# A change to a kernel

A Trainium2 kernel in Tile. Each change is traced through the code before it is run; then its result is given, and at the end why.

## The reference

~~~python
import jax, jax.numpy as jnp
from jax import lax
import numpy as np
D_MODEL = 1024
BATCH = 1
SEQ = 2048
DEPTH = 1
D_MIX = D_MODEL
D_MLSTM = D_MIX // 2
D_POOL = D_MIX - D_MLSTM
N_MLSTM_HEADS = 4
HEAD_DIM = D_MLSTM // N_MLSTM_HEADS
POOL_WINDOWS = (2, 4, 8, 16)
N_POOL_GROUPS = len(POOL_WINDOWS)
POOL_GROUP_DIM = D_POOL // N_POOL_GROUPS
N_DIRS = 2
N_GATE_COLS = N_DIRS * 2 * N_MLSTM_HEADS
D_IN_PROJ = 4 * D_MLSTM + N_GATE_COLS + D_POOL
D_FF = 4 * D_MODEL
CHUNK = 128
EPS = 1e-6
kernel_name = "hybrid_mlstm_pool_adaln_encoder"
def _rmsnorm(x, g):
    xf = x.astype(jnp.float32)
    y = xf * lax.rsqrt(jnp.mean(xf * xf, axis=-1, keepdims=True) + EPS)
    return (y * g.astype(jnp.float32)).astype(x.dtype)
def _modulate(h, shift, scale):
    return h * (1 + scale[:, None, :]) + shift[:, None, :]
def _mlstm_scan(q, k, v, log_i, log_f):
    B, H, S, Dh = q.shape
    nc = S // CHUNK
    def to_chunks(a):
        a = a.reshape((B, H, nc, CHUNK) + a.shape[3:])
        return jnp.moveaxis(a, 2, 0)
    xs = (to_chunks(q), to_chunks(k), to_chunks(v), to_chunks(log_f), to_chunks(log_i))
    tril = jnp.tril(jnp.ones((CHUNK, CHUNK), dtype=bool))
    def step(carry, inp):
        C, n, m = carry
        q_c, k_c, v_c, lf, li = inp
        b = jnp.cumsum(lf, axis=-1)
        d = b[..., :, None] - b[..., None, :] + li[..., None, :]
        d = jnp.where(tril, d, -jnp.inf)
        inter = b + m[..., None]
        m_t = jnp.maximum(inter, jnp.max(d, axis=-1))
        w = jnp.exp(d - m_t[..., None])
        a = jnp.exp(inter - m_t)
        s = jnp.einsum('bhtd,bhsd->bhts', q_c, k_c) * w
        num = (jnp.einsum('bhts,bhse->bhte', s, v_c)
               + a[..., None] * jnp.einsum('bhtd,bhde->bhte', q_c, C))
        den = jnp.sum(s, axis=-1) + a * jnp.einsum('bhtd,bhd->bht', q_c, n)
        h = num / jnp.maximum(jnp.abs(den), jnp.exp(-m_t))[..., None]
        b_last = b[..., -1]
        g = b_last[..., None] - b + li
        m_new = jnp.maximum(b_last + m, jnp.max(g, axis=-1))
        decay = jnp.exp(b_last + m - m_new)
        wk = jnp.exp(g - m_new[..., None])
        C_new = decay[..., None, None] * C + jnp.einsum('bhs,bhsd,bhse->bhde', wk, k_c, v_c)
        n_new = decay[..., None] * n + jnp.einsum('bhs,bhsd->bhd', wk, k_c)
        return (C_new, n_new, m_new), h
    init = (jnp.zeros((B, H, Dh, Dh), jnp.float32),
            jnp.zeros((B, H, Dh), jnp.float32),
            jnp.zeros((B, H), jnp.float32))
    _, hs = lax.scan(step, init, xs)
    return jnp.moveaxis(hs, 0, 2).reshape(B, H, S, Dh)
def _multiscale_pool(u, w_pool, pool_scale):
    B, S, _ = u.shape
    uf = u.astype(jnp.float32).reshape(B, S, N_POOL_GROUPS, POOL_GROUP_DIM)
    prefix = jnp.concatenate([jnp.zeros_like(uf[:, :1]), jnp.cumsum(uf, axis=1)], axis=1)
    t = jnp.arange(S)
    means = []
    for gi, win in enumerate(POOL_WINDOWS):
        lo = jnp.clip(t - win // 2, 0, S)
        hi = jnp.clip(t + win // 2, 0, S)
        p = prefix[:, :, gi]
        cnt = (hi - lo).astype(jnp.float32)
        means.append((p[:, hi] - p[:, lo]) / cnt[None, :, None])
    pooled = jnp.stack(means, axis=2)
    mixed = (pooled - uf).astype(u.dtype)
    y = jnp.einsum('bsgc,gce->bsge', mixed, w_pool).reshape(B, S, D_POOL)
    return y * pool_scale
def _mixer(h, w_in, b_igate, b_fgate, g_head, w_pool, pool_scale, w_out):
    B, S, _ = h.shape
    H = N_MLSTM_HEADS
    proj = jnp.einsum('bsd,dp->bsp', h, w_in)
    cuts = [D_MLSTM, 2 * D_MLSTM, 3 * D_MLSTM, 4 * D_MLSTM, 4 * D_MLSTM + N_GATE_COLS]
    q, k, v, o, gates, u = jnp.split(proj, cuts, axis=-1)
    def heads(a):
        return a.reshape(B, S, H, HEAD_DIM).transpose(0, 2, 1, 3).astype(jnp.float32)
    qh = heads(q) * (HEAD_DIM ** -0.5)
    kh = heads(k)
    vh = heads(v)
    gates = gates.astype(jnp.float32).reshape(B, S, N_DIRS, 2, H).transpose(2, 3, 0, 4, 1)
    log_i = gates[:, 0] + b_igate.astype(jnp.float32)[:, None, :, None]
    log_f = jax.nn.log_sigmoid(gates[:, 1] + b_fgate.astype(jnp.float32)[:, None, :, None])
    def flip(a):
        return jnp.flip(a, axis=2)
    h_fwd = _mlstm_scan(qh, kh, vh, log_i[0], log_f[0])
    h_bwd = flip(_mlstm_scan(flip(qh), flip(kh), flip(vh), flip(log_i[1]), flip(log_f[1])))
    hm = h_fwd + h_bwd
    hm = hm * lax.rsqrt(jnp.mean(hm * hm, axis=-1, keepdims=True) + EPS)
    hm = hm * g_head.astype(jnp.float32).reshape(H, 1, HEAD_DIM)
    hm = hm.transpose(0, 2, 1, 3).reshape(B, S, D_MLSTM)
    y_a = (jax.nn.sigmoid(o.astype(jnp.float32)) * hm).astype(h.dtype)
    y_b = _multiscale_pool(u, w_pool, pool_scale)
    y = jnp.concatenate([y_a, y_b], axis=-1)
    return jnp.einsum('bsm,md->bsd', y, w_out)
def setup_inputs(seed: int = 0) -> dict:
    key = jax.random.key(seed)
    ks = jax.random.split(key, 17)
    f32 = jnp.float32
    H = N_MLSTM_HEADS
    def nrm(k, shape, scale):
        return jax.random.normal(k, shape, f32) * scale
    x = nrm(ks[0], (BATCH, SEQ, D_MODEL), 1.0)
    c = nrm(ks[1], (BATCH, D_MODEL), 1.0)
    w_ada = nrm(ks[2], (DEPTH, D_MODEL, 6 * D_MODEL), D_MODEL ** -0.5)
    b_ada = nrm(ks[3], (DEPTH, 6 * D_MODEL), 0.02)
    g_mix = 1.0 + nrm(ks[4], (DEPTH, D_MODEL), 0.05)
    w_in = nrm(ks[5], (DEPTH, D_MODEL, D_IN_PROJ), D_MODEL ** -0.5)
    b_igate = nrm(ks[6], (DEPTH, N_DIRS, H), 0.1)
    b_fgate = (jnp.broadcast_to(jnp.linspace(3.0, 6.0, H, dtype=f32), (DEPTH, N_DIRS, H))
               + nrm(ks[7], (DEPTH, N_DIRS, H), 0.1))
    g_head = 1.0 + nrm(ks[8], (DEPTH, D_MLSTM), 0.05)
    w_pool = nrm(ks[9], (DEPTH, N_POOL_GROUPS, POOL_GROUP_DIM, POOL_GROUP_DIM), POOL_GROUP_DIM ** -0.5)
    pool_scale = 1.0 + nrm(ks[10], (DEPTH, D_POOL), 0.1)
    w_out = nrm(ks[11], (DEPTH, D_MIX, D_MODEL), D_MIX ** -0.5)
    g_ffn = 1.0 + nrm(ks[12], (DEPTH, D_MODEL), 0.05)
    w_ff1 = nrm(ks[13], (DEPTH, D_MODEL, D_FF), D_MODEL ** -0.5)
    w_ff2 = nrm(ks[14], (DEPTH, D_FF, D_MODEL), D_FF ** -0.5)
    g_final = 1.0 + nrm(ks[15], (D_MODEL,), 0.05)
    return {"x": x, "c": c, "w_ada": w_ada, "b_ada": b_ada, "g_mix": g_mix, "w_in": w_in,
            "b_igate": b_igate, "b_fgate": b_fgate, "g_head": g_head, "w_pool": w_pool,
            "pool_scale": pool_scale, "w_out": w_out, "g_ffn": g_ffn, "w_ff1": w_ff1,
            "w_ff2": w_ff2, "g_final": g_final}
def reference(x, c, w_ada, b_ada, g_mix, w_in, b_igate, b_fgate, g_head, w_pool,
              pool_scale, w_out, g_ffn, w_ff1, w_ff2, g_final):
    c_act = jax.nn.silu(c)
    for l in range(DEPTH):
        mod = c_act @ w_ada[l] + b_ada[l]
        sh1, sc1, gt1, sh2, sc2, gt2 = jnp.split(mod, 6, axis=-1)
        h = _modulate(_rmsnorm(x, g_mix[l]), sh1, sc1)
        x = x + gt1[:, None, :] * _mixer(h, w_in[l], b_igate[l], b_fgate[l], g_head[l],
                                         w_pool[l], pool_scale[l], w_out[l])
        h = _modulate(_rmsnorm(x, g_ffn[l]), sh2, sc2)
        a = jnp.square(jax.nn.relu(jnp.einsum('bsd,df->bsf', h, w_ff1[l])))
        x = x + gt2[:, None, :] * jnp.einsum('bsf,fd->bsd', a, w_ff2[l])
    return _rmsnorm(x, g_final)
_drawn_inputs = setup_inputs
def setup_inputs(seed=0):
    import zlib
    import numpy as np
    out = dict(_drawn_inputs(seed))
    spreads = {}
    factors = {'b_igate': 8.0, 'g_head': 5.602}
    for name, (base, spread) in spreads.items():
        noise = np.random.default_rng([zlib.crc32(name.encode()), seed]).standard_normal(out[name].shape)
        drawn = base * np.exp(spread * noise) if base else spread * noise
        out[name] = __import__('jax').numpy.asarray(drawn.astype(out[name].dtype))
    for name, factor in factors.items():
        out[name] = (out[name] * factor).astype(out[name].dtype)
    return out
~~~

## The kernel

This version passes the check below. Parts that the changes do not touch are left out, as marked.

~~~python
from contextlib import ExitStack
import concourse.bass as bass
import concourse.tile as tile
from concourse import mybir
from concourse.masks import make_identity
from concourse._compat import with_exitstack
F32 = mybir.dt.float32
F32R = mybir.dt.float32r
BF16 = mybir.dt.bfloat16
AF = mybir.ActivationFunctionType
ALU = mybir.AluOpType
PSUM = bass.MemoryType.PSUM
DRAM = bass.MemoryType.DRAM
P = 128
D = 1024
T = 2048
KT = D // P
NT = T // P
NB = T // 512
H = 4
DFF = 4096
NF = DFF // P
EPS = 1e-6
WIN = (2, 4, 8, 16)
NEG = -1.0e30
EVERY = 2
MODS = (range(16, 20), range(20, 28), range(28, 38), range(38, 48))
VG = 272
@with_exitstack
def block_kernel(ctx, tc, x, x_t, cb, w_ada, b_ada, g_mix, g_ffn, g_head, p_scale, w_col, w_vg,
                 w_v2, w_o, w_1, w_2, w_pool, b_gate, edge, g_fin, out):
    nc = tc.nc
# ... lines 33 to 43 stand in the diff
    def evt(name):
        return wp.tile([P, 516], F32, tag="ev", name=name, bufs=3)
    def mm(name):
        return psA.tile([P, 512], F32, tag="mm", name=name)
    def tp(name):
        return psA.tile([P, 512], F32, tag="tp", name=name)
    ident = const.tile([P, P], F32, name="ident")
    make_identity(nc, ident)
    ones = const.tile([P, P], F32, name="ones")
    gp.memset(ones, 1.0)
    mhalf = const.tile([P, 4], F32, name="mhalf")
    gp.memset(mhalf, -0.5)
    def small(name, src, n):
        t = const.tile([P, n], F32, name=name)
        dma(t, src)
        return t
    c_bc = wp.tile([P, D], F32, tag="bc", name="c_bc", bufs=1)
    c_row = raw("c_row")[0:1]
    dma(c_row, cb)
    bada = small("bada", b_ada, 48)
    gmix = small("gmix", g_mix, KT)
    mod = const.tile([P, 48], F32, name="mod")
    s1 = const.tile([P, KT], F32, name="s1")
    s2 = const.tile([P, KT], F32, name="s2")
    G2 = const.tile([P, 2, P], F32, name="G2")
    rstd2 = const.tile([P, NT], F32, name="rstd2")
    def late_consts():
        return (small("gffn", g_ffn, KT), small("ghead", g_head, H), small("pscale", p_scale, 4),
                small("bgate", b_gate, 2))
    qk_d = [[dram.tile([P, 2, 512], F32, name=f"qkd{h}_{b}") for b in range(NB)] for h in range(H)]
    kw_d = [[dram.tile([P, 4, P], F32, name=f"kwd{h}_{b}") for b in range(NB)] for h in range(H)]
    v_d = [dram.tile([H, P, 4, 129], F32, name=f"vd{b}") for b in range(NB)]
    o_d = [dram.tile([P, H, 512], F32, name=f"od{b}") for b in range(NB)]
    hm_d = [dram.tile([P, H, 512], F32, name=f"hmd{b}") for b in range(NB)]
    yb_d = [dram.tile([P, 4, 512], F32, name=f"ybd{b}") for b in range(NB)]
# ... lines 79 to 85 stand in the diff
        dma(w, w_ada[j])
        ve.scalar_tensor_tensor(w, w, 1.0, c_bc, ALU.mult, ALU.mult, accum_out=mod[:, j:j + 1])
        ve.tensor_tensor(mod[:, j:j + 1], mod[:, j:j + 1], bada[:, j:j + 1], ALU.add)
    def rstd_of(dst, ss, n):
        m = dst.shape[1]
        gp.tensor_scalar(dst, ss, 1.0 / n, EPS, ALU.mult, ALU.add)
        gp.tensor_tensor(dst, dst, mhalf[:, :m], ALU.pow)
    Hh, Hl = [None] * NB, [None] * NB
    with tc.tile_pool(name="pv", bufs=1) as pv, tc.tile_pool(name="psV", bufs=2, space=PSUM) as psV:
        sgc = pv.tile([P, D], F32, tag="xt", name="sgc", bufs=4)
        for n in range(2):
            q = slice(512 * n, 512 * n + 512)
            ps = tp(f"c{n}")
            pe.matmul(ps, ones[0:1, :], c_row[:, q], start=True, stop=True)
            sc.activation(sgc[:, q], ps, AF.Sigmoid)
            ve.tensor_tensor(c_bc[:, q], ps, sgc[:, q], ALU.mult)
        def stats(i, t):
            ss = rstd2[:, i:i + 1]
            junk = evt(f"jk{i}").bitcast(BF16)
            sc.activation(junk[:, :D], t, AF.Square, accum_out=ss)
            rstd_of(ss, ss, D)
# ... lines 107 to 113 stand in the diff
                t = pv.tile([P, D], F32, tag="xt", name=f"xt{i}", bufs=4)
                dma(t, x[i * P:(i + 1) * P, :])
                ts.append(t)
            for i in range(4):
                ve.tensor_scalar(ts[i], ts[i], stats(i, ts[i]), None, ALU.mult)
            h_tiles(0)
            return ts
        def later_block(b):
            dg = evt(f"dg{b}")[:, :512].rearrange("p (j n) -> p j n", j=4)
            for j in range(4):
                i = 4 * b + j
                t = raw(f"xs{i}")
                dma(t, x[i * P:(i + 1) * P, :])
                ve.tensor_scalar(dg[:, j], ident, stats(i, t), None, ALU.mult)
            h_tiles(b)
            xk = []
            for q in range(4):
                t = pv.tile([P, 2, 512], F32, tag="xt", name=f"xk{b}_{q}", bufs=4)
                dma(t, x_t[b, 2 * q:2 * q + 2].rearrange("a p n -> p a n"))
# ... lines 133 to 139 left out
        def split_k(b, k, src):
            hf = pv.tile([P, 512], F32, tag="hf", name=f"hf{b}_{k}", bufs=2)
            sc.activation(hf, src, AF.Identity, bias=mod[:, k:k + 1], scale=s1[:, k:k + 1])
            sc.copy(Hh[b][:, k, :], hf)
            ve.tensor_tensor(Hl[b][:, k, :], hf, asf(Hh[b][:, k, :]), ALU.subtract)
# ... lines 145 to 149 left out
        def norm_later(b, rb, xk, k):
            ve.tensor_tensor(xk[k], xk[k], rb, ALU.mult)
            split_k(b, k, xk[k])
        vgh, vgl, v2h, v2l = [], [], [], []
        def vg_weights():
            for p2 in range(KT // 2):
                r = raw(f"vg{p2}", 2 * VG).rearrange("p (a n) -> p a n", a=2)
                dma(r, w_vg[:, 2 * p2:2 * p2 + 2, :])
                hh = pv.tile([P, 2, VG], F32R, name=f"vgh{p2}")
                hl = pv.tile([P, 2, VG], F32R, name=f"vgl{p2}")
                sc.copy(hh, r)
                ve.tensor_tensor(hl, r, asf(hh), ALU.subtract)
                vgh.extend((hh[:, 0], hh[:, 1]))
                vgl.extend((hl[:, 0], hl[:, 1]))
            for p4 in range(KT // 4):
                r = raw(f"v2{p4}").rearrange("p (a n) -> p a n", a=4)
                dma(r, w_v2[:, 4 * p4:4 * p4 + 4, :])
                hh = wp.tile([P, 4, 256], F32R, tag="whi", name=f"v2h{p4}")
                hl = wp.tile([P, 4, 256], F32R, tag="wlo", name=f"v2l{p4}")
                sc.copy(hh, r)
                gp.tensor_tensor(hl, r, asf(hh), ALU.subtract)
                v2h.extend(hh[:, a] for a in range(4))
                v2l.extend(hl[:, a] for a in range(4))
        vacc = {}
        def vg_mm(i, k):
            b, j = divmod(i, 4)
            if k == 0 and i == 2:
                vacc[i] = (mm(f"vgp{i}"), mm(f"v2p{i}"))
            elif k == 0 and i == 3:
                vacc[i] = (tp(f"vgp{i}"), psV.tile([P, 512], F32, tag="v2", name=f"v2p{i}"))
            elif k == 0:
# ... lines 181 to 183 left out
            hh, hl = Hh[b][:, k, j * P:(j + 1) * P], Hl[b][:, k, j * P:(j + 1) * P]
            st, en = k == 0, k == KT - 1
            pe.matmul(pa[:, :VG], hh, vgh[k], start=st, stop=False)
            pe.matmul(pb[:, :256], hh, v2h[k], start=st, stop=False)
            pe.matmul(pa[:, :VG], hh, vgl[k], start=False, stop=False)
            pe.matmul(pb[:, :256], hh, v2l[k], start=False, stop=False)
            pe.matmul(pa[:, :VG], hl, vgh[k], start=False, stop=en)
            pe.matmul(pb[:, :256], hl, v2h[k], start=False, stop=en)
        def vg_out(i):
            b, j = divmod(i, 4)
            pa, pb = vacc.pop(i)
            g = G2.rearrange("p w (d h c) -> p d w h c", d=2, h=H)[:, :, :, :, i]
            ve.tensor_copy(g, pa[:, 0:16].rearrange("p (d w h) -> p d w h", d=2, w=2))
            vt = evt(f"vt{i}").rearrange("p (h e) -> p h e", h=H)
            sc.copy(vt[:, 0:2, 0:P], pa[:, 16:VG].rearrange("p (h e) -> p h e", h=2))
            ve.tensor_copy(vt[:, 2:4, 0:P], pb[:, 0:256].rearrange("p (h e) -> p h e", h=2))
            gp.memset(vt[:, :, P:P + 1], 1.0)
            dma(v_d[b][:, :, j, :].rearrange("h p e -> p h e"), vt)
        for k in range(KT):
            if k % 2 == 0:
                ada = big.tile([P, 4, D], F32, tag="big", name=f"ada_{k}")
# ... lines 205 to 211 left out
            ve.scalar_tensor_tensor(s1[:, k:k + 1], mod[:, 8 + k:9 + k], 1.0, gmix[:, k:k + 1],
                                    ALU.add, ALU.mult)
            norm_first(ts, k)
        for b in range(NB):
            if b + 1 < NB:
                dg, xk = later_block(b + 1)
            for j in range(4):
                for k in range(KT):
                    vg_mm(4 * b + j, k)
                    if j == 0 and k == 5 and b + 1 < NB:
                        rb = rms_rows(b + 1, dg)
                        for q in range(KT):
                            norm_later(b + 1, rb, xk, q)
                vg_out(4 * b + j)
    gstack = ExitStack()
    gc = gstack.enter_context(tc.tile_pool(name="gc", bufs=1))
# ... lines 228 to 231 left out
    def gate_rows(pg):
# ... lines 233 to 235 left out
        ps = tp("gT")
        pe.transpose(ps[:, 0:P], G2[:, 0], ident)
        pe.transpose(ps[:, P:2 * P], G2[:, 1], ident)
        ve.tensor_scalar(li, ps[:, 0:P], bgate[:, 0:1], None, ALU.add)
        ve.tensor_scalar(lf, ps[:, P:2 * P], bgate[:, 1:2], None, ALU.add)
        sc.activation(t0, lf, AF.Abs)
        sc.activation(t0, t0, AF.Exp, scale=-1.0)
        sc.activation(t0, t0, AF.Ln, bias=1.0)
        ve.scalar_tensor_tensor(lf, lf, 0.0, t0, ALU.min, ALU.subtract)
# ... lines 245 to 255 left out
        ps = tp("gL")
# ... lines 257 to 272 left out
        ps = tp("gM")
# ... lines 274 to 287 left out
        sc.activation(a, u, AF.Exp, bias=mp)
# ... lines 289 to 291 left out
        sc.activation(wk, v, AF.Exp, bias=ul)
        sc.activation(m_, m_, AF.Exp, scale=-1.0)
# ... lines 294 to 296 left out
        ps = tp("gC")
# ... lines 298 to 306 left out
        ps = tp("gD")
        pe.matmul(ps[:, 0:P], ones, dd, start=True, stop=True)
        ve.tensor_copy(decb, ps[:, 0:P])
    def col_weights(ci):
        r = raw(f"wr{ci}").rearrange("p (k n) -> p k n", k=KT)
        dma(r, w_col[ci])
        hh = wp.tile([P, KT, P], F32R, tag="whi", name=f"wh{ci}")
        hl = wp.tile([P, KT, P], F32R, tag="wlo", name=f"wl{ci}")
# ... lines 315 to 317 left out
    def col_mm(ci, b, w):
        hh, hl = w
        ps = mm(f"c{ci}_{b}")
# ... lines 321 to 329 left out
    with tc.tile_pool(name="pu", bufs=2) as pu, tc.tile_pool(name="psU", bufs=2, space=PSUM) as psU:
# ... lines 331 to 387 left out
    with tc.tile_pool(name="ps_", bufs=2) as sp, tc.tile_pool(name="psS", bufs=1, space=PSUM) as psS:
# ... lines 389 to 454 left out
        def scan(h, Cb):
            X = {}
            def s0(c):
                b, j = divmod(c, 4)
                if c % 2 == 0:
                    sl = slice(j * P, (j + 2) * P)
                    q2 = sp.tile([P, 2, 2 * P], F32, tag="q2", name=f"q2{h}_{c}")
                    dma(q2, qk_d[h][b][:, :, sl])
                    w2 = sp.tile([P, 2, P], F32, tag="w2", name=f"w2{h}_{c}")
                    dma(w2, kw_d[h][b][:, j:j + 2, :])
                    v2 = sp.tile([P, 2, 129], F32, tag="v2", name=f"v2{h}_{c}")
                    dma(v2, v_d[b][h, :, j:j + 2, :])
                    for a in range(2):
                        t = slice(a * P, (a + 1) * P)
                        X[c + a] = dict(q=q2[:, 0, t], k=q2[:, 1, t], w=w2[:, a], v=v2[:, a])
                ua = sp.tile([P, 2, 2, P], F32, tag="ua", name=f"ua{h}_{c}", bufs=4)
                r0 = h * NT + c
                dma(ua.rearrange("p a d n -> p (a d n)"),
                    ua_d[r0:r0 + 1].rearrange("r a d n -> r (a d n)").broadcast_to([P, 4 * P]))
                X[c].update(W=ua[:, 0], A=ua[:, 1])
            def s1(c):
                x_ = X[c]
                W, A = x_["W"], x_["A"]
                r0 = h * NT + c
                gp.affine_select(W[:, 0], W[:, 0], pattern=[[1, P]], compare_op=ALU.is_ge, fill=NEG,
                                 base=0, channel_multiplier=-1)
                gp.affine_select(W[:, 1], W[:, 1], pattern=[[-1, P]], compare_op=ALU.is_ge, fill=NEG,
                                 base=0, channel_multiplier=1)
                sc.activation(W[:, 0], W[:, 0], AF.Exp, bias=vcol[:, r0:r0 + 1])
                sc.activation(W[:, 1], W[:, 1], AF.Exp, bias=vcol[:, 64 + r0:65 + r0])
                S = psS.tile([P, 512], F32, tag="S", name=f"S{h}_{c}")
                pe.matmul(S[:, 0:P], x_["k"], x_["q"], start=True, stop=True)
                ve.tensor_tensor(W, W, S[:, 0:P].unsqueeze(1).broadcast_to([P, 2, P]), ALU.mult)
                ve.tensor_tensor(A, A, x_["q"].unsqueeze(1).broadcast_to([P, 2, P]), ALU.mult)
            def s2(c):
                x_ = X[c]
                W, A, v = x_["W"], x_["A"], x_["v"]
                a = c % 2
                r0 = h * NT + c
                num = psS.tile([P, 2, 256], F32, tag="num", name=f"n{h}_{c}", bufs=2)
                Cf = X.get("C")
                pe.matmul(num[:, 0, 0:129], W[:, 0], v, start=True, stop=c == 0)
                if c > 0:
                    pe.matmul(num[:, 0, 0:129], A[:, 0], Cf, start=False, stop=True)
                pe.matmul(num[:, 1, 0:129], W[:, 1], v, start=True, stop=c == NT - 1)
                if c < NT - 1:
                    pe.matmul(num[:, 1, 0:129], A[:, 1], Cb[c], start=False, stop=True)
# ... lines 502 to 506 left out
                    else:
                        ve.scalar_tensor_tensor(Cn, Cf, decb[:, r0:r0 + 1], kv, ALU.mult, ALU.add)
# ... lines 509 to 512 left out
                ve.scalar_tensor_tensor(den.unsqueeze(2), num[:, :, P:P + 1], -1.0, den.unsqueeze(2),
                                        ALU.mult, ALU.max)
                ve.reciprocal(den, den)
                if a == 0:
                    X["hm"] = sp.tile([P, 2, P], F32, tag="hm", name=f"hm{h}_{c}", bufs=2)
                    X["ss"] = sp.tile([P, 2], F32, tag="ss", name=f"hss{h}_{c}")
                hm, ss = X["hm"], X["ss"]
                ve.tensor_scalar(hm[:, a], num[:, 0, 0:P], den[:, 0:1], None, ALU.mult)
                ve.scalar_tensor_tensor(hm[:, a], num[:, 1, 0:P], den[:, 1:2], hm[:, a], ALU.mult, ALU.add)
                jk = sp.tile([P, P], BF16, tag="jk", name=f"jk{h}_{c}", bufs=1)
                sc.activation(jk, hm[:, a], AF.Square, accum_out=ss[:, a:a + 1])
                if a == 1:
                    rstd_of(ss, ss, P)
                    ve.tensor_tensor(hm, hm, ss.unsqueeze(2).broadcast_to([P, 2, P]), ALU.mult)
                    X[c]["hm"] = hm
            def s3(c):
                b, j = divmod(c, 4)
# ... lines 530 to 533 left out
                if j == 1:
                    X["e"] = sp.tile([P, 512], F32, tag="hme", name=f"hme{h}_{b}", bufs=1)
                e = X["e"]
                sc.mul(e[:, (j - 1) * P:(j + 1) * P], pt[:, 0:2 * P], ghead[:, h:h + 1])
# ... lines 538 to 541 left out
            yield
            s1(0)
            for c in range(NT + 2):
                if c + 2 < NT:
                    s0(c + 2)
                if c + 1 < NT:
                    s1(c + 1)
                yield
                if c < NT:
                    s2(c)
                yield
                if 2 <= c and c % 2 == 1:
                    s3(c - 2)
                yield
        def o_proj(h):
            w = col_weights(8 + h)
            for b in range(NB):
                ps = yield from col_mm(8 + h, b, w)
                e = evt(f"o{h}_{b}")[:, :512]
                sc.copy(e, ps)
                dma(o_d[b][:, h, :], e)
        def chain(*gs):
            for g in gs:
                yield from g
        Cb = [None] * NT
        for _ in qk_proj(0, Cb):
            pass
        for h in range(H):
            Cn = [None] * NT
            if h + 1 < H:
                fill = qk_proj(h + 1, Cn)
            else:
                fill = chain(*(o_proj(i) for i in range(H)))
            n = 0
            for _ in scan(h, Cb):
                n += 1
                if n % EVERY == 0:
                    next(fill, None)
            if h + 1 == H:
                mt = tp("modT")
                pe.transpose(mt[0:48, 0:P], mod, ident)
                me = evt("modTe")
                sc.copy(me[0:48, 0:P], mt[0:48, 0:P])
                dma(mod_d, me[0:48, 0:P])
                gt1 = wp.tile([P, D], F32, tag="bc", name="gt1", bufs=1)
                dma(gt1, mod_row(16))
            for _ in fill:
# ... lines 589 to 595 stand in the diff
                k = 4 * q + r
                pe.transpose(pt[:, r * P:(r + 1) * P], src[:, k * P:(k + 1) * P], ident)
            hf = evt(f"h2f{i}_{q}")[:, :512]
            for r in range(4):
# ... lines 600 to 613 stand in the diff
            hh = big.tile([P, 4, D], F32R, tag="big", name=f"woh{q}")
            hl = big.tile([P, 4, D], F32R, tag="big", name=f"wol{q}")
            for r in range(4):
                w = raw(f"wo{q}_{r}")
                dma(w, w_o[r] if q == 0 else wo_d[r])
                sc.copy(hh[:, r], w)
                ve.tensor_tensor(hl[:, r], w, asf(hh[:, r]), ALU.subtract)
                woh[4 * q + r], wol[4 * q + r] = hh[:, r], hl[:, r]
        Y, XR = {}, {}
        def y_prep(i):
            b, j = divmod(i, 4)
            sl = slice(j * P, (j + 1) * P)
            yh = po.tile([P, KT, P], F32R, tag="yh", name=f"yh{i}")
            yl = po.tile([P, KT, P], F32R, tag="yl", name=f"yl{i}")
            yb = po.tile([P, 4, P], F32, tag="yb", name=f"yb{i}")
            dma(yb, yb_d[b][:, :, sl])
            sc.copy(yh[:, 4:8], yb)
            ve.tensor_tensor(yl[:, 4:8], yb, asf(yh[:, 4:8]), ALU.subtract)
            ob = po.tile([P, 4, P], F32, tag="ob", name=f"ob{i}")
            dma(ob, o_d[b][:, :, sl])
            sc.activation(ob, ob, AF.Sigmoid)
            hb = po.tile([P, 4, P], F32, tag="hb", name=f"hb{i}")
            dma(hb, hm_d[b][:, :, sl])
            ve.tensor_tensor(hb, hb, ob, ALU.mult)
            sc.copy(yh[:, 0:4], hb)
            ve.tensor_tensor(yl[:, 0:4], hb, asf(yh[:, 0:4]), ALU.subtract)
            Y[i] = yh, yl
        def out_mm(i):
            yh, yl = Y.pop(i)
            acc = [psO.tile([P, 512], F32, tag="o", name=f"op{i}_{n}") for n in range(2)]
            for q in range(KT):
                k = (q + 4) % KT
                st, en = q == 0, q == KT - 1
                for n in range(2):
                    pe.matmul(acc[n], yh[:, k], woh[k][:, n * 512:n * 512 + 512], start=st, stop=False)
                for n in range(2):
                    pe.matmul(acc[n], yh[:, k], wol[k][:, n * 512:n * 512 + 512], start=False, stop=False)
                for n in range(2):
                    pe.matmul(acc[n], yl[:, k], woh[k][:, n * 512:n * 512 + 512], start=False, stop=en)
            return acc
        def out_post(i, acc):
            xt = raw(f"xo{i}")
            dma(xt, x[i * P:(i + 1) * P, :])
            xr = po.tile([P, D], F32, tag="xr", name=f"xr{i}")
            for n in range(2):
# ... lines 659 to 670 stand in the diff
            acc = out_mm(i)
# ... lines 672 to 777 stand in the diff
    def cols(v):
        return np.ascontiguousarray(v.reshape(-1, P).T)
    w_in = a["w_in"][0].reshape(KT, P, 2576).transpose(1, 0, 2)
    order = list(range(0, 1024, P)) + list(range(1536, 2048, P)) + list(range(2064, 2576, P))
    edge = np.ones((4, 16), np.float32)
    for g, w in enumerate(WIN):
        h = w // 2
        for t in range(h):
            edge[g, t] = w / (t + h)
        for t in range(8):
            cnt = min(8 - t, h) + h
            edge[g, 8 + t] = w / cnt
    bg = np.stack([np.repeat(a["b_igate"][0].reshape(-1), NT),
                   np.repeat(a["b_fgate"][0].reshape(-1), NT)], axis=1)
    d = {
        "x": a["x"][0],
        "x_t": a["x"][0].T.reshape(KT, P, NB, 512).transpose(2, 0, 1, 3),
        "cb": a["c"],
        "w_ada": a["w_ada"][0].T.reshape(48, P, D),
# ... lines 797 to 804 left out
        "w_o": a["w_out"][0].reshape(KT, P, D),
        "w_1": a["w_ff1"][0].reshape(KT, P, NF, P).transpose(2, 1, 0, 3).reshape(NF, P, D),
        "w_2": a["w_ff2"][0].reshape(NF, P, D),
        "w_pool": a["w_pool"][0].transpose(2, 0, 1),
        "b_gate": bg,
        "edge": np.broadcast_to(edge.reshape(1, 64), (P, 64)),
        "g_fin": a["g_final"].reshape(1, D),
    }
    return {k: np.ascontiguousarray(v, dtype=v.dtype) for k, v in d.items()}
def kernel(**inputs):
# ... lines 815 to 819 left out
    for name, v in _layout({k: np.asarray(v) for k, v in inputs.items()}).items():
        arrays[f"in_{name}"] = v
        args.append(nc.dram_tensor(f"in_{name}", v.shape, mybir.dt.from_np(v.dtype),
                                   kind="ExternalInput").ap())
    args.append(nc.dram_tensor("out_0_dram", _OUT, F32, kind="ExternalOutput").ap())
# ... lines 825 to 827 left out
    return r.results[0]["out_0_dram"].reshape(1, T, D)
~~~

## The check

Each version is built for the chip and then run in the instruction-level simulator with its race detector on. The run must end, and the outputs must be finite and agree with the reference within bounds. A version can fail by a data race, a semaphore race, a deadlock, NaN or inf, wrong values, a read of memory that it has not written, or a refusal by the build. The simulator fills memory that was never written with NaN and refuses most reads of bytes that still belong to an earlier tile. Tile gives a tile its slot at its first write; tiles of one tag take their slots in the order in which the code first writes them, while other ready work may be reordered; a deadlock over slots is found when the kernel is built. The race detector takes semaphore waits and drains, with what follows from them, as order. Queue order serves between TensorE's matmuls and transposes, except in the row-tile case below; on another engine it does not order a compute instruction's write after an earlier compute instruction's read, whatever the distance. It also counts as data races, when nothing orders them, two engines on one PSUM bank and 32-partition quadrant, reads included; two matmuls from different row tiles of one tiling mode into one bank and quadrant; and two Pool instructions in which different Q7 cores both read or both write the same 16 partitions, the cores being counted from each operand's start partition. A wait on an engine's compute instruction covers its earlier compute instructions. Most reads of SBUF or PSUM bytes last written under another tensor's name are refused, padding included.

## Change 1, to the kernel above

~~~diff
--- before.py
+++ after.py
@@ -33,11 +33,13 @@
     ve, sc, gp, pe, dma = nc.vector, nc.scalar, nc.gpsimd, nc.tensor, nc.sync.dma_start
     def asf(ap):
         return ap.bitcast(F32)
+    dram = ctx.enter_context(tc.tile_pool(name="dram", bufs=1, space=DRAM))
     const = ctx.enter_context(tc.tile_pool(name="const", bufs=1))
-    big = ctx.enter_context(tc.tile_pool(name="big", bufs=8))
-    wp = ctx.enter_context(tc.tile_pool(name="wp", bufs=2))
-    dram = ctx.enter_context(tc.tile_pool(name="dram", bufs=1, space=DRAM))
-    psA = ctx.enter_context(tc.tile_pool(name="psA", bufs=2, space=PSUM))
+    big = ctx.enter_context(tc.tile_pool(name="big", bufs=7))
+    mix = ExitStack()
+    big8 = mix.enter_context(tc.tile_pool(name="big8", bufs=1))
+    wp = mix.enter_context(tc.tile_pool(name="wp", bufs=2))
+    psA = mix.enter_context(tc.tile_pool(name="psA", bufs=2, space=PSUM))
     def raw(name, n=D):
         t = wp.tile([P, D], F32, tag="raw", name=name, bufs=3)
         return t[:, :n]
@@ -79,7 +81,11 @@
     ua_d = dram.tile([H * NT, 2, 2, P], F32, name="uad")
     mod_d = dram.tile([48, P], F32, name="modd")
     wo_d = [dram.tile([P, D], F32, name=f"wod{g}") for g in range(4)]
-    x1_d = [dram.tile([P, D], F32, name=f"x1d{i}") for i in range(NT)]
+    xa_d = [[dram.tile([P, 2, D], F32, name=f"xad{c}_{q}") for q in range(8)] for c in range(4)]
+    h2_d = [dram.tile([P, KT, 512], F32, name=f"h2d{b}") for b in range(NB)]
+    th_d = [dram.tile([4, P, 4, 512], F32, name=f"thd{s}") for s in range(2)]
+    tw_d = [dram.tile([7, P, 4, 512], F32, name=f"twd{c}") for c in range(4)]
+    a_d = [[dram.tile([4, P, 7, 4, P], F32, name=f"ad{c}_{s}") for s in range(2)] for c in range(4)]
     def mod_col(j, w=None):
         if w is None:
             w = raw(f"ada{j}")
@@ -107,7 +113,7 @@
             return ss
         def h_tiles(b):
             Hh[b] = big.tile([P, KT, 512], F32R, tag="big", name=f"Hh{b}")
-            Hl[b] = big.tile([P, KT, 512], F32R, tag="big", name=f"Hl{b}")
+            Hl[b] = (big8 if b == NB - 1 else big).tile([P, KT, 512], F32R, tag="big", name=f"Hl{b}")
         def first_block():
             ts = []
             for i in range(4):
@@ -589,7 +595,8 @@
                 pass
             Cb = Cn
     gstack.close()
-    def tile_T(src, i, dst_h, dst_l, j):
+    def tile_T(src, i):
+        b, j = divmod(i, 4)
         for q in range(2):
             pt = tp(f"h2T{i}_{q}")
             for r in range(4):
@@ -600,14 +607,37 @@
                 k = 4 * q + r
                 sc.activation(hf[:, r * P:(r + 1) * P], pt[:, r * P:(r + 1) * P], AF.Identity,
                               bias=mod[:, 24 + k:25 + k], scale=s2[:, k:k + 1])
-            f3 = hf.rearrange("p (r n) -> p r n", r=4)
-            hh = dst_h[:, 4 * q:4 * q + 4, j * P:(j + 1) * P]
-            ve.tensor_copy(hh, f3)
-            ve.tensor_tensor(dst_l[:, 4 * q:4 * q + 4, j * P:(j + 1) * P], f3, asf(hh), ALU.subtract)
-    H2 = {}
-    def h2_tiles(b):
-        H2[b] = (big.tile([P, KT, 512], F32R, tag="big", name=f"H2h{b}"),
-                 big.tile([P, KT, 512], F32R, tag="big", name=f"H2l{b}"))
+            dma(h2_d[b][:, 4 * q:4 * q + 4, j * P:(j + 1) * P], hf.rearrange("p (r n) -> p r n", r=4))
+    BANK = "xywzxwz"
+    NP = len(BANK)
+    def b_sums(load, stores, j4):
+        t = [j4(f"j{n}") for n in range(4)]
+        b11, b12, b21, b22 = t
+        load(t)
+        ve.tensor_tensor(b11, b12, b11, ALU.subtract)
+        ve.tensor_tensor(b12, b22, b12, ALU.subtract)
+        ve.tensor_tensor(b22, b22, b11, ALU.subtract)
+        ve.tensor_tensor(b21, b21, b22, ALU.subtract)
+        for place, n in stores:
+            dma(place, (b11, b22, b12, b21)[n])
+    def h_sums(s, k, j4):
+        lo, hi = h2_d[2 * s], h2_d[2 * s + 1]
+        def load(t):
+            for n, src in enumerate((lo[:, k], hi[:, k], lo[:, 4 + k], hi[:, 4 + k])):
+                dma(t[n], src)
+        b_sums(load, [(th_d[s][n, :, k], n) for n in range(4)], j4)
+    def h_src(s):
+        lo, hi, t = h2_d[2 * s], h2_d[2 * s + 1], th_d[s]
+        return [lo[:, 0:4], t[1], t[2], t[0], lo[:, 4:8], t[3], hi[:, 4:8]]
+    def b_operand(src, name, r4):
+        t = big.tile([P, 2, 4, 512], F32R, tag="big", name=name)
+        for k in range(0, 4, 2):
+            r = r4(f"r{name}_{k}").rearrange("p (k n) -> p k n", k=2)
+            dma(r, src[:, k:k + 2])
+            sc.copy(t[:, 0, k:k + 2], r)
+            ve.tensor_tensor(t[:, 1, k:k + 2], r, asf(t[:, 0, k:k + 2]), ALU.subtract)
+        return t
+    HB = []
     with tc.tile_pool(name="po", bufs=2) as po, tc.tile_pool(name="psO", bufs=4, space=PSUM) as psO:
         woh, wol = {}, {}
         for q in (1, 0):
@@ -659,12 +689,18 @@
                 s_ = slice(n * 512, n * 512 + 512)
                 ve.tensor_tensor(xr[:, s_], acc[n], gt1[:, s_], ALU.mult)
             ve.tensor_tensor(xt, xt, xr, ALU.add)
-            dma(x1_d[i], xt)
+            dma(xa_d[0][4 * (i // 8) + i % 4][:, i // 4 % 2], xt)
             sc.activation(xr, xt, AF.Square, accum_out=rstd2[:, i:i + 1])
             rstd_of(rstd2[:, i:i + 1], rstd2[:, i:i + 1], D)
-            if i < 8:
-                ve.tensor_scalar(xr, xt, rstd2[:, i:i + 1], None, ALU.mult)
+            ve.tensor_scalar(xr, xt, rstd2[:, i:i + 1], None, ALU.mult)
             XR[i] = xr
+        def halves(i):
+            two = {}
+            def j4(name):
+                n = len(two)
+                two[n] = raw(f"{name}s0_{i}") if n % 2 == 0 else two[n - 1]
+                return two[n][:, 512 * (n % 2):512 * (n % 2) + 512]
+            return j4
         y_prep(0)
         y_prep(1)
         for i in range(NT):
@@ -672,106 +708,219 @@
             out_post(i, acc)
             if i + 2 < NT:
                 y_prep(i + 2)
-            if 1 <= i <= 8:
-                b, j = divmod(i - 1, 4)
-                if j == 0:
-                    h2_tiles(b)
-                tile_T(XR[i - 1], i - 1, H2[b][0], H2[b][1], j)
-    gfin = wp.tile([P, D], F32, tag="bc", name="gfin", bufs=1)
-    dma(gfin, g_fin.broadcast_to([P, D]))
-    with tc.tile_pool(name="pf", bufs=1) as pf, tc.tile_pool(name="psF", bufs=4, space=PSUM) as psF:
-        gt2 = pf.tile([P, D], F32, name="gt2")
+            if i:
+                tile_T(XR[i - 1], i - 1)
+            if 9 <= i < 13:
+                h_sums(0, i - 9, halves(i))
+            if i >= 13:
+                HB.append(b_operand(h_src(0)[i - 13], f"hb0_{i - 13}", raw))
+        tile_T(XR[NT - 1], NT - 1)
+    mix.close()
+    with tc.tile_pool(name="pf", bufs=1) as pf, tc.tile_pool(name="psF", bufs=2, space=PSUM) as psF:
+        gt2 = pf.tile([P, D], F32, tag="row", name="gt2")
         dma(gt2, mod_row(40))
-        def ff_weights(src, f, nm, pool, fold):
-            r = raw(f"{nm}r{f}")
-            dma(r, src[f])
-            if fold:
-                gp.tensor_tensor(r, r, gt2, ALU.mult)
-            hh = pool.tile([P, D], F32R, tag="whi", name=f"{nm}h{f}", bufs=2)
-            hl = pool.tile([P, D], F32R, tag="wlo", name=f"{nm}l{f}", bufs=2)
-            sc.copy(hh, r)
-            ve.tensor_tensor(hl, r, asf(hh), ALU.subtract)
+        gfin = None
+        def r4(name):
+            return pf.tile([P, D], F32, tag="r4", name=name, bufs=6)
+        def e2(name):
+            return pf.tile([P, 512], F32, tag="e2", name=name, bufs=8)
+        def j4(name):
+            return pf.tile([P, 512], F32, tag="s2", name=name, bufs=8)
+        def split(src, name):
+            hh = pf.tile([P, 4, P], F32R, tag="ah", name=f"{name}h", bufs=8)
+            hl = pf.tile([P, 4, P], F32R, tag="al", name=f"{name}l", bufs=8)
+            s3 = src.rearrange("p (k n) -> p k n", k=4)
+            sc.copy(hh, s3)
+            ve.tensor_tensor(hl, s3, asf(hh), ALU.subtract)
             return hh, hl
-        def h2_late(i):
-            b, j = divmod(i, 4)
-            if j == 0:
-                h2_tiles(b)
-            xr = raw(f"x1r{i}")
-            dma(xr, x1_d[i])
-            ve.tensor_scalar(xr, xr, rstd2[:, i:i + 1], None, ALU.mult)
-            tile_T(xr, i, H2[b][0], H2[b][1], j)
-        def final(t, dst, parts=1):
-            ss = pf.tile([P, 2], F32, tag="ss", name=f"fss{t}", bufs=2)
-            junk = evt(f"fj{t}").bitcast(BF16)
-            n = D // parts
-            for p in range(parts):
-                sc.activation(junk[:, :n], dst[:, p * n:p * n + n], AF.Square, accum_out=ss[:, p:p + 1])
-            if parts == 2:
-                ve.tensor_tensor(ss[:, 0:1], ss[:, 0:1], ss[:, 1:2], ALU.add)
-            rstd_of(ss[:, 0:1], ss[:, 0:1], D)
-            for p in range(parts):
-                q = slice(p * n, p * n + n)
-                ve.scalar_tensor_tensor(dst[:, q], dst[:, q], ss[:, 0:1], gfin[:, q], ALU.mult, ALU.mult)
-                dma(out[t * P:(t + 1) * P, q], dst[:, q])
-        todo = []
-        NC = NF // 2
-        for sb in range(2):
-            acc = [big.tile([P, 4, D], F32, tag="big", name=f"acc{sb}_{n}") for n in range(2)]
-            for i in range(8):
-                dma(acc[i // 4][:, i % 4], x1_d[8 * sb + i])
-            for fc in range(NC):
-                ah, al = {}, {}
-                w1 = [ff_weights(w_1, 2 * fc + e, f"a{sb}_", wp, False) for e in range(2)]
-                w2 = [ff_weights(w_2, 2 * fc + e, f"b{sb}_", pf, True) for e in range(2)]
-                for b in range(2):
-                    hh, hl = H2[2 * sb + b]
-                    for e in range(2):
-                        wh, wl = (w.rearrange("p (k n) -> p k n", k=KT) for w in w1[e])
-                        ps = mm(f"f{sb}_{fc}_{b}{e}")
-                        for k in range(KT):
-                            pe.matmul(ps, wh[:, k], hh[:, k], start=k == 0, stop=False)
-                            pe.matmul(ps, wh[:, k], hl[:, k], start=False, stop=False)
-                            pe.matmul(ps, wl[:, k], hh[:, k], start=False, stop=k == KT - 1)
-                        t = evt(f"t{sb}_{fc}_{b}{e}")[:, :512]
-                        sc.activation(t, ps, AF.Relu)
-                        ve.scalar_tensor_tensor(t, ps, 0.0, t, ALU.max, ALU.mult)
-                        ah[b, e] = pf.tile([P, 512], F32R, tag=f"ah{b}{e}", name=f"ah{sb}_{fc}_{b}{e}")
-                        al[b, e] = pf.tile([P, 512], F32R, tag=f"al{b}{e}", name=f"al{sb}_{fc}_{b}{e}")
-                        sc.copy(ah[b, e], t)
-                        ve.tensor_tensor(al[b, e], t, asf(ah[b, e]), ALU.subtract)
-                if sb == 0 and 2 <= fc < 6:
-                    h2_late(6 + fc)
-                for i in range(8):
-                    b, j = divmod(i, 4)
-                    sl = slice(j * P, (j + 1) * P)
-                    ps = [psF.tile([P, 512], F32, tag="f2", name=f"g{sb}_{fc}_{i}{n}") for n in range(2)]
-                    last = sb == 1 and fc == NC - 1 and i == 7
-                    for ns in ((0,), (1,)) if last else ((0, 1),):
-                        for e in range(2):
-                            wh, wl = w2[e]
-                            st, en = e == 0, e == 1
-                            for n in ns:
-                                pe.matmul(ps[n], ah[b, e][:, sl], wh[:, n * 512:n * 512 + 512], start=st, stop=False)
-                            for n in ns:
-                                pe.matmul(ps[n], ah[b, e][:, sl], wl[:, n * 512:n * 512 + 512], start=False, stop=False)
-                            for n in ns:
-                                pe.matmul(ps[n], al[b, e][:, sl], wh[:, n * 512:n * 512 + 512], start=False, stop=en)
-                    dst = acc[b][:, j]
-                    urgent = ExitStack()
-                    if last:
-                        urgent.enter_context(tc.high_priority())
-                    for n in range(2):
-                        s_ = slice(n * 512, n * 512 + 512)
-                        ve.tensor_tensor(dst[:, s_], ps[n], dst[:, s_], ALU.add)
-                    if fc == NC - 1 and sb == 0:
-                        if i % 2 == 0:
-                            h2_late(12 + i // 2)
-                        todo.append((i, dst))
-                    elif fc == NC - 1:
-                        final(8 + i, dst, 2 if last else 1)
-                    elif todo and i % 4 == 3:
-                        final(*todo.pop(0))
-                    urgent.close()
+        def product(bank, A, B, start):
+            (ah, al), (bh, bl) = A, (B[:, 0], B[:, 1])
+            for k in range(4):
+                for n, (a, b) in enumerate(((ah, bh), (ah, bl), (al, bh))):
+                    pe.matmul(bank, a[:, k], b[:, k], start=start and k == 0 and n == 0,
+                              stop=k == 3 and n == 2, skip_group_check=not start)
+        def w_sums(c, k):
+            lo, hi = w_2[8 * c + k], w_2[8 * c + 4 + k]
+            def load(t):
+                for n, src in enumerate((lo[:, 0:512], lo[:, 512:], hi[:, 0:512], hi[:, 512:])):
+                    dma(t[n], src)
+                    gp.tensor_tensor(t[n], t[n], gt2[:, 512 * (n % 2):512 * (n % 2) + 512], ALU.mult)
+                for n, place in ((0, 0), (2, 4), (3, 6)):
+                    dma(tw_d[c][place, :, k], t[n])
+            b_sums(load, [(tw_d[c][(3, 1, 2, 5)[n], :, k], n) for n in range(4)], j4)
+        def w_src(c):
+            return [tw_d[c][n] for n in range(NP)]
+        class First:
+            def __init__(self, s, c, i):
+                self.s, self.c, self.i = s, c, i
+                self.name = f"f{s}{c}{i}"
+            def prep(self):
+                n, A = self.name, []
+                self.A = A
+                lo, hi = r4(f"{n}w0"), r4(f"{n}w1")
+                dma(lo, w_1[8 * self.c + self.i])
+                dma(hi, w_1[8 * self.c + 4 + self.i])
+                a11, a12, a21, a22 = lo[:, :512], lo[:, 512:], hi[:, :512], hi[:, 512:]
+                def s_(k):
+                    return pf.tile([P, 512], F32, tag="s2", name=f"{n}s{k}", bufs=8)
+                A.append(split(a11, f"{n}0"))
+                yield
+                s1, s2_ = s_(1), s_(2)
+                ve.tensor_tensor(s1, a21, a22, ALU.add)
+                ve.tensor_tensor(s2_, s1, a11, ALU.subtract)
+                A.append(split(s2_, f"{n}1"))
+                yield
+                s3 = s_(3)
+                ve.tensor_tensor(s3, a11, a21, ALU.subtract)
+                A.append(split(s3, f"{n}2"))
+                yield
+                A.append(split(s1, f"{n}3"))
+                yield
+                A.append(split(a12, f"{n}4"))
+                yield
+                A.append(split(a22, f"{n}5"))
+                yield
+                ve.tensor_tensor(s2_, a12, s2_, ALU.subtract)
+                A.append(split(s2_, f"{n}6"))
+                yield
+            def post(self, p, ps):
+                n = self.name
+                def relu2(dst, src):
+                    sc.activation(dst, src, AF.Relu)
+                    sc.activation(dst, dst, AF.Square)
+                def store(o, t):
+                    dma(a_d[self.c][self.s][:, :, o, self.i, :].rearrange("j p t -> p j t"),
+                        t.rearrange("p (j t) -> p j t", j=4))
+                if p == 0:
+                    self.m1 = e2(f"{n}m")
+                    sc.copy(self.m1, ps)
+                elif p == 1:
+                    self.u2 = e2(f"{n}u")
+                    ve.tensor_tensor(self.u2, ps, self.m1, ALU.add)
+                elif p == 2:
+                    self.u3 = self.m1
+                    ve.tensor_tensor(self.u3, ps, self.u2, ALU.add)
+                elif p == 3:
+                    self.c22 = e2(f"{n}c22")
+                    ve.tensor_tensor(self.c22, ps, self.u3, ALU.add)
+                    relu2(self.c22, self.c22)
+                    store(5, self.c22)
+                elif p == 4:
+                    self.c11 = e2(f"{n}c11")
+                    relu2(self.c11, ps)
+                    store(0, self.c11)
+                elif p == 5:
+                    self.c21 = self.u3
+                    ve.tensor_tensor(self.c21, ps, self.u2, ALU.add)
+                    relu2(self.c21, self.c21)
+                    store(4, self.c21)
+                else:
+                    c12 = self.u2
+                    ve.tensor_tensor(c12, ps, self.u2, ALU.add)
+                    relu2(c12, c12)
+                    t1, t3 = e2(f"{n}t1"), e2(f"{n}t3")
+                    ve.tensor_tensor(t1, c12, self.c22, ALU.add)
+                    store(3, t1)
+                    ve.tensor_tensor(t3, self.c11, c12, ALU.subtract)
+                    store(2, t3)
+                    t2 = c12
+                    ve.tensor_tensor(t2, t1, self.c11, ALU.subtract)
+                    store(1, t2)
+                    t4 = e2(f"{n}t4")
+                    ve.tensor_tensor(t4, self.c21, t2, ALU.subtract)
+                    store(6, t4)
+        class Second:
+            def __init__(self, c, s, j):
+                self.c, self.s, self.j = c, s, j
+                self.q = 4 * s + j
+                self.name = f"g{c}{s}{j}"
+            def prep(self):
+                n, A = self.name, []
+                self.A = A
+                self.acc = [r4(f"{n}acc{h}") for h in range(2)]
+                for p in range(NP):
+                    r = pf.tile([P, 512], F32, tag="s2", name=f"{n}r{p}", bufs=8)
+                    dma(r, a_d[self.c][self.s][self.j, :, p].rearrange("p i t -> p (i t)"))
+                    A.append(split(r, f"{n}{p}"))
+                    if p == 2:
+                        for h in range(2):
+                            dma(self.acc[h], xa_d[self.c][self.q][:, h])
+                    yield
+            def post(self, p, ps):
+                n, acc = self.name, self.acc
+                c11, c12, c21, c22 = (acc[h][:, 512 * g:512 * g + 512] for h in range(2) for g in range(2))
+                def add(dst, src):
+                    ve.tensor_tensor(dst, src, dst, ALU.add)
+                if p == 0:
+                    self.m1 = e2(f"{n}m")
+                    sc.copy(self.m1, ps)
+                elif p == 1:
+                    self.u2 = e2(f"{n}u")
+                    ve.tensor_tensor(self.u2, ps, self.m1, ALU.add)
+                elif p == 2:
+                    self.u3 = self.m1
+                    ve.tensor_tensor(self.u3, ps, self.u2, ALU.add)
+                elif p == 3:
+                    add(self.u3, ps)
+                    add(c21, self.u2)
+                    add(c12, self.u2)
+                    add(c22, self.u3)
+                elif p == 4:
+                    add(c11, ps)
+                elif p == 5:
+                    add(c21, ps)
+                    if self.c == 3:
+                        self.final(1)
+                    else:
+                        dma(xa_d[self.c + 1][self.q][:, 1], acc[1])
+                else:
+                    add(c12, ps)
+                    if self.c == 3:
+                        self.final(0)
+                    else:
+                        dma(xa_d[self.c + 1][self.q][:, 0], acc[0])
+            def final(self, h):
+                dst = self.acc[h]
+                t = 8 * self.s + 4 * h + self.j
+                ss = pf.tile([P, 1], F32, tag="ss", name=f"ss{t}", bufs=2)
+                junk = e2(f"fj{t}").bitcast(BF16)
+                sc.activation(junk, dst, AF.Square, accum_out=ss)
+                rstd_of(ss, ss, D)
+                for g in range(2):
+                    q = slice(512 * g, 512 * g + 512)
+                    ve.scalar_tensor_tensor(dst[:, q], dst[:, q], ss, gfin[:, q], ALU.mult, ALU.mult)
+                    dma(out[t * P:(t + 1) * P, q], dst[:, q])
+        sets = [([First(s, c, i) for c in range(4) for i in range(4)], h_src(s), f"hb{s}") for s in range(2)]
+        sets += [([Second(c, s, j) for s in range(2) for j in range(4)], w_src(c), f"wb{c}") for c in range(4)]
+        jobs = [lambda k=k: h_sums(1, k, j4) for k in range(4)]
+        jobs += [lambda c=c, k=k: w_sums(c, k) for c in range(4) for k in range(4)]
+        quads = [(q, m) for m in range(len(sets)) for q in sets[m][0]]
+        ops = {0: HB}
+        while len(HB) < NP:
+            HB.append(b_operand(sets[0][1][len(HB)], f"hb0_{len(HB)}", r4))
+        for _ in quads[0][0].prep():
+            pass
+        for n, (q, m) in enumerate(quads):
+            if m == 2 and gfin is None:
+                gfin = pf.tile([P, D], F32, tag="row", name="gfin")
+                dma(gfin, g_fin.broadcast_to([P, D]))
+            last = n + 1 < len(quads) and quads[n + 1][1] != m
+            nxt = quads[n + 1][0].prep() if n + 1 < len(quads) else iter(())
+            if last:
+                ops[m + 1] = []
+            for p in range(NP):
+                if p < 4:
+                    ps = psF.tile([P, 512], F32, tag=BANK[p], name=f"{q.name}{BANK[p]}")
+                    q_ps = q.__dict__.setdefault("ps", {})
+                    q_ps[BANK[p]] = ps
+                ps = q.ps[BANK[p]]
+                product(ps, q.A[p], ops[m][p], p < 4)
+                q.post(p, ps)
+                next(nxt, None)
+                if last:
+                    ops[m + 1].append(b_operand(sets[m + 1][1][p], f"{sets[m + 1][2]}_{p}", r4))
+                if p == 3 and jobs and (n < 8 or n % 2 == 0):
+                    jobs.pop(0)()
 _OUT = (T, D)
 def _layout(a):
     import numpy as np
~~~

### Trace

1. Hunks in order.
- Pools: `dram` moves first, `big` drops to 7 slots, and `big8`, `wp`, `psA` go into an `ExitStack` named `mix`.
- DRAM: `x1_d` goes; `xa_d`, `h2_d`, `th_d`, `tw_d`, `a_d` come.
- `Hl[3]` moves to `big8`.
- `tile_T` now stores to `h2_d`; `b_sums`, `h_sums`, `h_src`, `b_operand` and `BANK` are new.
- `out_post` writes `xa_d` and scales `xr` for all i; the i loop gains `h_sums(0, ..)` and three `HB` operands.
- The feed-forward becomes seven products per 2x2 block, with psF tags x, y, w, z and pf tags row, r4, e2, s2, ah, al, ss.

2. `big` slots. `Hh0`, `Hl0` and four `ada` tiles make 6. The later Hh/Hl pairs reuse ada slots, whose readers lie in the k loop before block 1. At the peak, Hh0..3 and Hl0..2 hold 7, with Hl3 in `big8`. Then `woh`/`wol` take 4 and `HB` at i = 13, 14, 15 takes 3, which makes 7. The last four HB operands follow `out_mm(15)`, so their slots come free.

3. SBUF in the last phase.
- big: 7 x 16384 = 114688.
- pf: row 4096, r4 24576, e2 16384, s2 16384, ah 16384, al 16384 = 94208, plus ss 64 after padding to 32 bytes.
- const as printed, padded: ident 512, ones 512, mhalf 32, bada 192, gmix 32, mod 192, s1 32, s2 32, G2 1024, rstd2 64, and four late ones 128 = 2752.
- Sum 211712. The Trainium skill's SBUF page gives about 208 KiB usable, so about 1,100 remain. `wp` and `big8` are closed by `mix.close()`. An unseen const tile of a few hundred bytes would still fit. Narrow, but it fits.

4. PSUM. psF has 4 tags x 2 = 8 banks; psA and psO are closed by then. In the mix phase 4 + 4 = 8.

5. Is the algebra right? `b_sums` leaves T1 = b12-b11 in b11, T3 = b22-b12 in b12, T2 = b22-T1 in b22, and b21-T2 in b21. `h_src` gives B11, T2, T3, T1, B21, B21-T2, B22. `First.prep` gives a11, S2 = a21+a22-a11, S3 = a11-a21, S1, a12, a22, S4 = a12-S2. The pairs are Winograd's. u2 = p0+p1, u3 = u2+p2, c22 = u3+p3, c11 = p0+p4 (bank x), c21 = u2+p2+p5 (bank w), c12 = u2+p3+p6 (bank z). Expanded, all four blocks are correct, the minus sign of T4 being inside the operand B21-T2.

6. Does start=False add onto the right bits? p4, p5, p6 run with `start=False` on x, w, z, whose 512 columns were set by p0, p2, p3 of the same quad. The PSUM page says the bits change only by TensorE, and that `last_mm` has no effect. The next quad's start lands in the other slot of its tag, a different bank, so nothing clears the bits in between. The read of p0 by `sc.copy(self.m1, ps)` comes before p4 in the code; Tile tracks that as a write after read. The page allows a synchronised read in mid-group. `skip_group_check=not start` covers the reopened group.

7. Second layer. Its A is the transpose: A12 = c21, A21 = c12. Stores: 0 c11, 4 c21, 5 c22, 3 t1 = c12+c22 (S1), 1 t2 = t1-c11 (S2), 2 t3 = c11-c12 (S3), 6 t4 = c21-t2 (S4). These match Second's order. `tw_d` places 0 B11, 4 B21, 6 B22, 3 T1, 1 T2, 2 T3, 5 B21-T2: the same order. The three direct stores precede the overwrites in the code, so the overwrites wait for them. a_d is stored as [j, p, o, i, t] and loaded as `[j, :, p]`, [P, 4, P] flattened to 512, so i is the k index, matching `w_2[8 * c + k]`.

8. Token rows. Tile i goes to `xa_d[0][4 * (i // 8) + i % 4]`, half `i // 4 % 2`. i = 0 gives q 0 half 0; i = 6 gives q 2 half 1; i = 15 gives q 7 half 1. `final` uses 8s+4h+j: s 1, h 1, j 3 gives 15. Half 1 is complete at p5 (c22 at p3, c21 at p5) and half 0 at p6, just when each is stored or finalised.

9. DRAM written before read? `h_sums(0)` at i = 9 needs h2 tiles 0..7; `tile_T` has run through tile 8. HB at i = 14 reads th_d after the sums at i = 9..12. Jobs: n = 0..3 are h_sums(1), n = 4..7 w_sums(0), and even n 8..30 the other twelve, 20 in all. hb1 loads at n = 15, wb0 at n = 31, wb1 at n = 39. First(0, 0, ..) fills a_d[0][0] at n 0..3, and Second reads it from n 31. Every c has all four i stored by n = 31.

10. `gfin` shares the one slot of tag row with gt2. Its write comes at n = 32 and the last gt2 reader is the job at n = 30. No cycle.

11. Slot cycles. ah/al: the next quad's operand p needs the slot of operand p-1 of this quad, read by a product already issued. ops[m+1][p] takes the slot of ops[m][p] just after its last product. e2: seven tiles per First quad, 8 slots; the next u takes a slot of this quad's tiles, whose readers are this quad's own post. s2: s1, s2_, s3 plus four j tiles is 7. r4 at a set's end: two acc, four operand rows, then the next acc, which can take the slot of an operand row once that is split; that needs nothing loaded later. In the mix phase raw has 3 slots and `halves` holds 2. The same-tag waits all point backwards.

12. The names "j0".."j3" repeat over jobs. Loop tiles that default to the variable's name show that repeats are normal. `halves` returns the even tile for odd n, halves 0 and 512, disjoint.

13. Operands. Every operand of `product` is an F32R tile written through `sc.copy` or a subtract; its outputs are one bank of 512. DVE adds take one PSUM input. `gp.tensor_tensor` touches SBUF only. `junk` is 512 fp32 viewed as 1024 bf16. `rstd_of` on [P, 1] uses `mhalf[:, :1]`. b_sums reads b12 then rewrites it on the same engine; Tile records that dependency.

14. Weighing. No fault found on the printed lines. The riskiest new access is the accumulation of p4..p6 onto a stopped bank that has been read; `ps = q.ps[BANK[p]]`, with a private bank per quad, closes it. The SBUF margin of about 1,100 bytes and Winograd's rounding (still three-term hi/lo products) are the remaining doubts. The version is expected to pass.

Verdict before the run: it passes the check (chance of passing: 82 in 100).

### Result

The version passed the check. It also gave the right result on a Trainium2 chip.

## Why change 1 passed

A near version produced NaN or inf:

~~~text
NonfiniteError: twd3_188 has 131072 nan elements, 100%
~~~

From that version to this one:

~~~diff
--- before.py
+++ after.py
@@ -920,5 +920,5 @@
                 if last:
                     ops[m + 1].append(b_operand(sets[m + 1][1][p], f"{sets[m + 1][2]}_{p}", r4))
-                if p == 3 and jobs and m < 2 and n % 2 == 0 or p == 3 and jobs and n < 4:
+                if p == 3 and jobs and (n < 8 or n % 2 == 0):
                     jobs.pop(0)()
 _OUT = (T, D)
~~~

`tw_d[3]` is loaded into the last set only after `w_sums` has stored it, and nothing but `jobs.pop(0)()` runs those stores. There are 20 jobs: 4 `h_sums`, then 16 `w_sums`. With `(n < 8 or n % 2 == 0)` jobs run at n = 0..7 (8) and at even n from 8 to 30 (12), so all 20 are done by n = 30. That precedes `wb3`, built at n = 55, and also the refill of tag "row" by `gfin` at n = 32, after which `gt2` is gone.

The near version ran n = 0..3 (4) and even n from 4 to 30 (14): 18 jobs. `m < 2` then closed the gate, so `w_sums(3, 2)` and `w_sums(3, 3)` never ran. `dma(r, src[:, k:k + 2])` with k = 2 read 128 x 2 x 512 = 131072 elements that nobody wrote, which is the count in the message, 100% NaN, on `twd3`. The rule is the stated one that unwritten memory holds NaN; the code supplies the missing writes.

The trace in hindsight. The forecast was right. Step 9 decided it: it counted 4 + 4 + 12 = 20 jobs by n = 30 and set them against the loads at n = 15, 31 and 39. Recounted, these hold, and `wb3` follows at n = 55. Step 10 is right that the last `gt2` reader is at n = 30. 

Step 14 put the greatest risk in the reused banks, while the near run broke in the job schedule; step 9 had closed that. Steps 2 and 3 leaned partly on left-out lines (the `ada` readers, possible unseen const tiles). The pass settles the SBUF doubt, the rounding doubt and the reopened accumulation groups; the chip result was right too.

To carry over. Where a loop condition meters out a list of deferred stores, count the trips that satisfy it against the list's length, and place the last store before its first load and before any shared slot it reads is refilled.
